# A change to a kernel

A Trainium2 kernel in raw Bass. Each change is traced through the code before it is run; then its result is given, and at the end why.

## The inputs

From the reference program:

~~~python
D_MODEL = 1024
BATCH = 1
SEQ = 512
DEPTH = 2
GRID_W = 64
CTX_LEN = 256
N_MIXERS = 4
F32 = jnp.float32
RMS_EPS = 1e-6
L2_EPS = 1e-6
ROPE_BASE = 10000.0
NA_HEADS = 16
NA_HEAD_DIM = D_MODEL // NA_HEADS
NA_WIN_ROWS = 8
NA_WIN_COLS = 16
GDN_HEADS = 8
GDN_HEAD_DIM = D_MODEL // GDN_HEADS
GDN_WIDTH = GDN_HEADS * GDN_HEAD_DIM
GDN_CONV = 3
GDN_CHUNK = 64
DIFF_HEADS = 8
DIFF_HEAD_DIM = D_MODEL // (2 * DIFF_HEADS)
DIFF_Q_BLOCK = 128
HY_ORDER = 2
HY_CONV = 3
HY_EMB_DIM = 33
HY_FILTER_WIDTH = 64
HY_MAX_DECAY = math.log(1e-2) / 0.3
HY_MIN_DECAY = math.log(1e-2) / 1.5
FFN_DIM = 2816
MOE_EXPERTS = 8
MOE_TOP_K = 2
MOE_FFN_DIM = 1408
kernel_name = 'hybrid_latent_diffusion_block'
~~~

## The kernel

This version passes the check below. Parts that the changes do not touch are left out, as marked.

~~~python
from contextlib import ExitStack
import numpy as np
import concourse.bass as bass
from concourse import mybir
F32 = mybir.dt.float32
U32 = mybir.dt.uint32
ALU = mybir.AluOpType
ACT = mybir.ActivationFunctionType
AX = mybir.AxisListType
P = 128
D = 1024
KD = D // P
CTX, LAT = 256, 512
TOK = CTX + LAT
GRID_R, GRID_C = 8, 64
BANK = 512
EPS = 1e-6
SLOT = 4096
SLOTS = 4
NA_HEADS, NA_HD = 16, 64
NA_PAIRS = NA_HEADS // 2
WIN_R, WIN_C = 8, 16
DR = 2 * WIN_R - 1
DC = 2 * WIN_C - 1
BIAS_DC = 2 * DC + 1
BIAS_RUN = 48 * DR
WIN = 256
# ... lines 28 to 30 left out
MASKED = -1e30
FFN = 2816
EXPERTS = 8
EFF = 1408
# ... lines 35 to 43 stand in the diff
C_BLK = C_CUMB + P
C_BEFORE = C_BLK + P
C_LEVF = C_BEFORE + P
C_LEVB = C_LEVF + 6 * CH
C_CUM64F = C_LEVB + 6 * CH
C_CUM64B = C_CUM64F + CH
C_STRICTF = C_CUM64B + CH
C_STRICTB = C_STRICTF + CH
# ... lines 52 to 69 stand in the diff
        c0 = np.clip(qcol - WIN_C // 2, 0, GRID_C - WIN_C)[:, None]
        kcol = start + np.arange(32)[None, :]
        c[:, C_WMASK + 32 * v:C_WMASK + 32 * v + 32] = np.where((kcol >= c0) & (kcol < c0 + WIN_C), 0.0, MASKED)
    c[:, C_CUMF:C_CUMF + P] = same & (row <= col)
    c[:, C_CUMB:C_CUMB + P] = same & (row >= col)
# ... lines 75 to 93 left out
S_C = 0
S_ADAB = S_C + 2 * KD
# ... lines 96 to 104 left out
def small_inputs(x):
    def groups(a):
# ... lines 107 to 112 left out
    parts = [
# ... lines 114 to 127 left out
    t[:, DC - 15:DC + 16, :] = rpb.transpose(0, 2, 1)[:, ::-1, ::-1]
    return np.concatenate([t.reshape(-1), np.zeros(BIAS_RUN, rpb.dtype)])
class Core:
    pass
# ... lines 132 to 140 stand in the diff
    m.ht = sb("hidden", KD * TOK)
    m.ring = sb("weight_ring", SLOTS * SLOT)
    m.work = sb("work", 19500)
    m.const = sb("constants", C_ALL)
    m.small = sb("small_inputs", S_ALL)
    m.mod = sb("modulation", 2 * 48 * 2)
    m.moda = sb("modulation_scale", 2 * 2 * KD * 2)
# ... lines 148 to 154 stand in the diff
    m.MOD = m.mod[:, :].rearrange("p (l c k v) -> p l c k v", l=2, c=6, k=KD)
    m.MODA = m.moda[:, :].rearrange("p (l n k v) -> p l n k v", l=2, n=2, k=KD)
    return m
def cut(m, at, cols):
    return m.work[:, at:at + cols]
def const(m, at, cols=P):
    return m.const[:, at:at + cols]
def semaphores(m, phase, names):
    return [m.ctx.enter_context(m.nc.semaphore(f"{phase}_{n}")) for n in names.split()]
def slot(m, n):
    return m.ring[:, n * SLOT:(n + 1) * SLOT]
ADA_EARLY = BANK // P
def modulation_scale(m, l, norm):
# ... lines 168 to 321 stand in the diff
        m.sq_base = [0, 0]
    sems = m.sq_sems + m.sq_base
    m.sq_base = [m.sq_base[0] + KD, m.sq_base[1] + KD - 2]
    return sems
def collect_squares(m, pool, sems, e, first=0):
    squared, collected, squared_0, collected_0 = sems
    pool.wait_ge(squared, squared_0 + e + 1)
    if e > 1:
        pool.wait_ge(collected, collected_0 + e - 1)
# ... lines 331 to 349 stand in the diff
            def _(sp):
                ahead(sp)
        @block.tensor
        def _(pe):
            for t in tiles:
                for src in (m.sq_sum, m.sq):
                    mm = nc.tensor.matmul(m.psum[0][:, t:t + 1], src[:, t * P:(t + 1) * P], const(m, C_MEAN, 1), start=(src is m.sq_sum),
                                          stop=(src is m.sq))
            mm.then_inc(summed, 1)
            pe.wait_ge(inverted, inverted_0 + 1)
            for b, (t0, t1, _) in enumerate(parts):
                for t in range(t0 // P, t1 // P):
                    mm = nc.tensor.matmul(m.psum[1 + b][:, t * P - t0:(t + 1) * P - t0], rs[:, t:t + 1].to_broadcast([P, P]), const(m, C_IDENT),
                                          start=True, stop=True)
                mm.then_inc(spread, 1)
        @block.scalar
        def _(act):
            nc.scalar.activation(warm, const(m, C_EPS, 1), ACT.Sqrt).then_inc(root, 1)
            act.wait_ge(summed, summed_0 + 1)
            nc.scalar.activation(rs[:, first // P:], m.psum[0][:, first // P:TOK // P], ACT.Sqrt, bias=const(m, C_EPS, 1)).then_inc(root, 1)
            for k in range(KD):
                for b, (t0, t1, v) in enumerate(parts):
                    act.wait_ge(scaled, scaled_0 + k * n + b + 1)
                    nc.scalar.activation(m.H[:, k, t0:t1], m.H[:, k, t0:t1], ACT.Identity, bias=m.MOD[:, layer, 3 * norm, k, v:v + 1],
                                         scale=m.MODA[:, layer, norm, k, v:v + 1]).then_inc(hidden, 1)
        @block.vector
        def _(dve):
            dve.wait_ge(root, root_0 + 2)
            nc.vector.reciprocal(rs[:, first // P:], rs[:, first // P:]).then_inc(inverted, 1)
            for k in range(KD):
                for b, (t0, t1, _) in enumerate(parts):
                    dve.wait_ge(spread, spread_0 + b + 1)
                    nc.vector.tensor_tensor(m.H[:, k, t0:t1], m.X[:, k, t0:t1], m.psum[1 + b][:, 0:t1 - t0], ALU.mult).then_inc(scaled, 1)
# ... lines 383 to 390 left out
def load_attention_bias(m, sp, pair):
    for h in range(2):
        src = bass.AP(tensor=m.dram["bias"].tensor, offset=(pair * 2 + h) * (BIAS_DC * DR), ap=[[DR, 16], [1, 8], [1, BIAS_RUN]])
        sp.dma_start(attention_bias(m)[:, h, :], src).then_inc(m.na_bias_in, 16)
def attention_ahead(m):
    m.na_w_in = semaphores(m, "na", "w_in0 w_in1")
    m.na_bias_in, = semaphores(m, "na", "bias_in")
    def ahead(sp):
        for u in range(2):
            load_attention_weights(m, sp, u, u)
        load_attention_bias(m, sp, 0)
    return ahead
# ... lines 403 to 413 stand in the diff
    def area(cols):
        at[0] += cols
        assert at[0] <= 19500 - 2 * BIAS_RUN
        return cut(m, at[0] - cols, cols)
# ... lines 418 to 422 left out
    sq = area(2 * P)
    ss, rstd = (area(6 * 4).rearrange("p (t g) -> p t g", t=6) for _ in range(2))
    table = attention_bias(m)
    bm = area(2 * 6 * WIN).rearrange("p (u h v n) -> p u h v n", u=2, h=2, v=3)
    S = area(4 * BANK).rearrange("p (s h n) -> p s h n", s=2, h=2)
# ... lines 428 to 430 left out
    ident = const(m, C_IDENT)
    adaw = dram["ada_w"].rearrange("l (k p) n -> l p k n", p=P)
    ORDER = (4, 5, 0, 1, 2, 3)
# ... lines 434 to 437 left out
    BATCHES = ((0, 4), (4, 6))
    NORM = {3: 0, 5: 1}
    ADA_SLABS = 2
    ADA_STEP, ADA_SUM_STEP = 1, 2
    ada_steps = ring_steps(2 * ADA_SLABS, 4)
    ada_rows = m.ring[:, SLOT + 3 * KD * P + 4 * P:2 * SLOT]
    def ada_slab(s):
        return m.ring[:, 2 * SLOT + s * KD * WIN:2 * SLOT + (s + 1) * KD * WIN].rearrange("p (k n) -> p k n", k=KD)
    def raw(t):
# ... lines 447 to 458 left out
    with nc.Block() as block:
        @block.sync
        def _(sp):
            def shift_v(u):
                sp.dma_start(vs[0:64, :, :], v[64:128, u, 2:5, :]).then_inc(shifted, 16)
                sp.dma_start(vs[64:128, :, :], v[0:64, u, 3:6, :]).then_inc(shifted, 16)
            sp.wait_ge(v_out, 6)
            shift_v(0)
            def body(i, u, pair, more):
                if more:
                    sp.wait_ge(bias_used, pair + 1)
                    load_attention_bias(m, sp, pair + 1)
                if not isinstance(i, int):
                    sp.wait_ge(projected, pair * 6 + 6)
                    load_attention_weights(m, sp, u, pair + 2)
                for j in range(ADA_SLABS):
                    s, _, _, before = ada_steps[u * ADA_SLABS + j]
                    sp.wait_ge(ada_used, i * (2 * ADA_SLABS) + before)
                    col = pair * (WIN * ADA_SLABS) + (2 * D + WIN * j)
                    sp.dma_start(ada_slab(s), adaw[0][:, :, bass.ds(col, WIN)]).then_inc(ada_in[s], 16)
                if not more:
                    sp.wait_ge(flipped, NA_PAIRS * 3)
                    sp.wait_ge(ada_summed, NA_PAIRS)
                    ahead(sp)
                if more:
                    sp.wait_ge(v_out, pair * 6 + 12)
                    sp.wait_ge(weighted, pair * N + 2 * N)
                    shift_v(1 - u)
            pairs(sp, body)
        @block.gpsimd
        def _(pool):
            def square(t, pair):
                pool.wait_ge(raw_out, pair * 6 + (t + 1))
                if t or not isinstance(pair, int) or pair:
                    pool.wait_ge(summed, pair * 6 + t)
                nc.gpsimd.tensor_tensor(sq, raw(t), raw(t), ALU.mult).then_inc(squared, 1)
            def bias(n, u):
                h, var = divmod(n, 3)
                src = table[:, h, :].rearrange("p (c r) -> p c r", r=DR)
                last = 47 - WIN_SHIFT[var]
                src = src[:, last - 31:last + 1, 0:WIN_R][:, ::-1, ::-1]
                mask = const(m, C_WMASK + 32 * var, 32).unsqueeze(2).broadcast_to([P, 32, WIN_R])
                nc.gpsimd.tensor_tensor(bm[:, u, h, var, :].rearrange("p (c r) -> p c r", r=WIN_R), src, mask,
                                        ALU.add).then_inc(bias_ready, 1)
            for t in range(6):
                square(t, 0)
            pool.wait_ge(bias_in, 32)
            for t in range(6):
# ... lines 507 to 515 stand in the diff
                for t in range(6):
                    square(t, pair + 1)
                    if t == 0:
                        pool.wait_ge(bias_in, pair * 32 + 64)
                    bias(t, 1 - u)
                pool.wait_ge(bias_ready, pair * 6 + 12)
                pool.sem_inc(bias_used, 1)
            pairs(pool, body)
        @block.tensor
        def _(pe):
            pe.sem_inc(ada_used, 2 * ADA_SLABS)
            pe.sem_inc(weighted, N)
# ... lines 528 to 536 left out
            def flip(g, pair):
                pe.wait_ge(scaled, pair * 2 + (g // 2 + 1))
# ... lines 539 to 580 left out
            def body(i, u, pair, more):
# ... lines 582 to 587 left out
                for n in range(N):
# ... lines 589 to 604 left out
                    for h in range(2):
                        pe.wait_ge(probs, (pair * N + n) * 2 + h + 1)
                        pe.wait_ge(turned_out, (pair * N + n) * 2 + h + 1)
                        for c in range(cols(n) // P):
                            mm = nc.tensor.transpose(m.psum[2 + h][:, c * P:(c + 1) * P], S[:, n % 2, h, c * P:(c + 1) * P], ident)
# ... lines 610 to 616 stand in the diff
                        pe.wait_ge(ada_out, pair + 1)
                        for g in range(2 * ADA_SLABS):
                            mm = nc.tensor.matmul(m.psum[5][:, CTX + 2 * g:CTX + 2 * g + 2], ada_rows[:, g * P:(g + 1) * P], const(m, C_FOUR, 2),
                                                  start=True, stop=True)
                        mm.then_inc(ada_summed, 1)
                    pe.wait_ge(turned_out, (pair * N + n) * 2 + 4)
                    if n == 0:
                        pe.wait_ge(out_copied, pair * 2 + 1)
                    if n == FIRST_LAT:
                        pe.wait_ge(out_copied, pair * 2 + 2)
# ... lines 627 to 637 left out
                    mm.then_inc(weighted, 1)
# ... lines 639 to 641 left out
        def _(act):
# ... lines 643 to 648 left out
            def take_root(batch, pair):
                t0, t1 = BATCHES[batch]
# ... lines 651 to 656 left out
            def exp(n, pair):
                for h in range(2):
                    b = 4 * (2 * (n % 2) + h)
                    act.wait_ge(maxed, (pair * N + n) * 2 + h + 1)
                    nc.scalar.activation(S[:, n % 2, h, 0:cols(n)], S[:, n % 2, h, 0:cols(n)], ACT.Exp,
                                         bias=stats[:, b:b + 1], accum_out=stats[:, b + 2:b + 3]).then_inc(exped, 1)
# ... lines 663 to 698 left out
        def _(dve):
# ... lines 700 to 703 left out
            def sums(t, pair):
                dve.wait_ge(squared, pair * 6 + (t + 1))
                nc.vector.tensor_reduce(ss[:, t], sq.rearrange("p (g n) -> p g n", g=4), AX.X, ALU.add).then_inc(summed, 1)
            def scale(batch, pair):
                t0, t1 = BATCHES[batch]
# ... lines 709 to 747 left out
            def body(i, u, pair, more):
                for n in range(N):
# ... lines 750 to 765 left out
                    if n == 3:
                        dve.wait_ge(weighted, pair * N + FIRST_LAT + N)
                        dve.wait_ge(ada_summed, pair + 1)
                        nc.vector.tensor_copy(m.O[:, bass.ds(pair, 1), 0:CTX], m.psum[5][:, 0:CTX].unsqueeze(1))
                        groups, first = 2 * ADA_SLABS, 2 * KD
                        b = m.small[:, bass.ds(pair * groups + (S_ADAB + first), groups)].unsqueeze(2).broadcast_to([P, groups, 2])
                        nc.vector.tensor_tensor(
                            m.mod[:, bass.ds(pair * (2 * groups) + 2 * first, 2 * groups)].rearrange("p (g v) -> p g v", v=2),
                            m.psum[5][:, CTX:CTX + 2 * groups].rearrange("p (g v) -> p g v", v=2), b, ALU.add).then_inc(mod_sum, 1)
                        dve.wait_ge(mod_sum, pair + 1)
                        dve.sem_inc(out_copied, 1)
                    if more and n == 5:
                        scale(1, pair + 1)
# ... lines 779 to 785 stand in the diff
        same = [x for x in range(n_slabs) if x % n_slots == j % n_slots]
        at = same.index(j)
        before = n_slabs + same[at - 1] + 1 if at else same[-1] + 1
# ... lines 789 to 843 stand in the diff
    wi = m.dram["ffn_w_in"][0].rearrange("(k p) (s n) -> p s k n", p=P, s=2)
    for ab in range(2):
        sp.dma_start(swiglu_chunk(m, c)[:, ab], wi[:, ab, :, column]).then_inc(m.ffn_w_in[c], 16)
def swiglu_ahead(m):
    m.ffn_w_in = semaphores(m, "ffn", "w_in0 w_in1")
    def ahead(sp):
        for c in range(2):
            load_swiglu_chunk(m, sp, c, slice(c * P, (c + 1) * P))
    return ahead
def swiglu(m):
    nc, dram = m.nc, m.dram
    FK = FFN // P
    CHUNKS = 2
    HT = TOK // 2
# ... lines 858 to 865 stand in the diff
    G = cut(m, 0, FK * TOK).rearrange("p (k t) -> p k t", k=FK)
    sa = cut(m, FK * TOK, TOK).rearrange("p (h t) -> p h t", h=2)
    p1, p5, u2 = (cut(m, (FK + 1) * TOK + n * HT, HT) for n in range(3))
    ada_rows = cut(m, (FK + 1) * TOK + 3 * HT, P)
    up = m.ring[:, 2 * SLOT:4 * SLOT]
    T1, T2, T4 = (up[:, n * HK * HT:(n + 1) * HK * HT].rearrange("p (k t) -> p k t", k=HK) for n in range(3))
    T3 = m.H[:, 0:HK, HT:TOK]
    ada_slab = up[:, 3 * HK * HT:3 * HK * HT + ADA * KD * P].rearrange("p (k n) -> p k n", k=KD)
    acc = up[:, 3 * HK * HT + ADA * KD * P:3 * HK * HT + 3 * ADA * KD * P // 2].rearrange("p (v n) -> p v n", v=2)[:, :, 0:ADA * P]
    adaw = dram["ada_w"][1].rearrange("(k p) n -> p k n", p=P)
    wo = dram["ffn_w_out"][0].rearrange("(k p) n -> p k n", p=P)
    B = m.psum
    UP = ("P1", "P5", "P6", "P2", "P7", "P3", "P4")
    CREDIT = 2 * len(UP)
    def raw(c, ab, half):
# ... lines 881 to 898 left out
    sums = square_sums(m)
    squared, collected, _, collected_0 = sums
# ... lines 901 to 904 left out
        before = sum(HELD[x][y] == n for x in range(r) for y in range(4))
        return buffer_in[n], (0 if n < 4 else 16 * FK) + 16 * (before + 1)
    with nc.Block() as block:
# ... lines 908 to 944 left out
        def _(pool):
# ... lines 946 to 963 left out
            for r in range(PAIRS):
                a, b, c, d, e = (buffers[n] for n in HELD[r])
                at = 4 * FK + 4 * r
# ... lines 967 to 1070 left out
        def _(act):
# ... lines 1072 to 1090 left out
            for e in range(KD):
                r, row = divmod(e, 2)
# ... lines 1093 to 1098 left out
                at = 4 * FK + 4 + 2 * e
# ... lines 1100 to 1108 left out
        def _(dve):
# ... lines 1110 to 1116 left out
            with dve.Fori(0, FK // CHUNKS) as i:
                for c in range(CHUNKS):
# ... lines 1119 to 1143 left out
                    at = i * CHUNKS + c
                    nc.vector.tensor_tensor(G[:, bass.ds(at, 1), lo], sa[:, 0:1], x[:, 0:HT].unsqueeze(1), ALU.mult).then_inc(gated, 1)
                    dve.wait_ge(ada_product, i * 4 + 2 * c + 4)
                    early = 48 + ADA_EARLY
                    bias = m.small[:, bass.ds(i * (CHUNKS * ADA) + (S_ADAB + early + c * ADA), ADA)].unsqueeze(2).broadcast_to([P, ADA, 2])
# ... lines 1149 to 1154 left out
            def add(r, name):
                n = OUT.index(name)
                x, y, z = (B[3 * (r % 2) + b] for b in range(3))
                bank = {"P1": x, "P2": z, "P5": y, "P6": x, "P3": y, "P7": x, "P4": z}[name]
                dve.wait_ge(product, out_done(r, name))
                if len(OUT) * r + n:
                    dve.wait_ge(added, len(OUT) * r + n)
# ... lines 1162 to 1167 left out
                op.then_inc(added, 1)
            dve.wait_ge(product, UP_DONE)
            dve.wait_ge(gated, 2 * FK + 4)
            nc.vector.tensor_tensor(OT1, G[:, 0:HF, hi], G[:, 0:HF, lo], ALU.subtract).then_inc(tokens_ok, 1)
            dve.wait_ge(tokens_ok, 4)
            nc.vector.tensor_tensor(OT2, G[:, HF:FK, hi], OT1, ALU.subtract).then_inc(tokens_ok, 1)
            add(0, "P1")
            add(0, "P2")
            dve.wait_ge(weights_ok, 4 * FK + 3)
            nc.vector.tensor_tensor(OT3, G[:, HF:FK, hi], OT3, ALU.subtract).then_inc(tokens_ok, 1)
            add(0, "P5")
            dve.wait_ge(tokens_ok, 5)
            nc.vector.tensor_tensor(OT4, G[:, HF:FK, lo], OT2, ALU.subtract).then_inc(tokens_ok, 1)
            for r in range(PAIRS):
                for name in OUT[3 if r == 0 else 0:]:
                    add(r, name)
# ... lines 1184 to 1190 stand in the diff
    SLABS = 6
    TURNS = 2 * EXPERTS
    HALF = 2 * P
    I32 = mybir.dt.int32
    w_in = semaphores(m, "moe", "w_in0 w_in1 w_in2 w_in3 w_in4 w_in5")
    out_in = semaphores(m, "moe", "out_in0 out_in1")
    gathered = semaphores(m, "moe", "gathered0 gathered1")
    scattered = semaphores(m, "moe", "scattered0 scattered1")
    (logits, logits_row, logits_turned, h_turned, h_even, h_odd, x_rows, rows_out, h_stored, rows_stored, gain_rows, gain_out, logits_ok, top,
     weights, route_exp, routed, ranked, rank_ok, table_ok, now_ok, built, picked, idx_ok, idx_kept, x_turned, x_out, product, silu_ok, gated,
     summed, sum_out, gate_ok, pool_go, ys_free) = semaphores(
# ... lines 1202 to 1204 left out
    at = [0]
# ... lines 1206 to 1211 left out
    HT = slab_4.rearrange("p (t d) -> p t d", t=4)
# ... lines 1213 to 1224 left out
    small = area(4 * 4).rearrange("p (w t) -> p w t", w=4)
# ... lines 1226 to 1236 left out
    hidden = dram["hidden_rows"]
    wi = dram["moe_w_in"].rearrange("l e (k p) (s n) -> (l e) p s k n", p=P, s=2)
    wo = dram["moe_w_out"].rearrange("l e (k p) n -> (l e) p k n", p=P)
    ident = const(m, C_IDENT)
    B = m.psum
# ... lines 1242 to 1418 left out
        def _(act):
            act.wait_ge(logits, 1)
            nc.scalar.copy(lrow[0:8, :], B[6][0:8, :]).then_inc(logits_row, 1)
            for n in range(1, 8, 2):
                act.wait_ge(h_turned, n + 1)
                nc.scalar.copy(HT[:, n // 2, BANK:D], B[n % 4][:, :]).then_inc(h_odd, 1)
            for t in range(4):
                act.wait_ge(h_even, t + 1)
                act.wait_ge(h_odd, t + 1)
                nc.scalar.dma_start(hidden[t * P:(t + 1) * P, :], HT[:, t, :]).then_inc(h_stored, 16)
            act.wait_ge(weights, 1)
            nc.scalar.activation(small[:, 1, :], small[:, 0, :], ACT.Exp).then_inc(route_exp, 1)
            for n in range(8):
                act.wait_ge(x_rows, n + 1)
                nc.scalar.copy(RT[:, n // 2, (n % 2) * BANK:(n % 2 + 1) * BANK], B[n % 4][:, :]).then_inc(rows_out, 1)
            for half in range(2):
                act.wait_ge(gain_rows, half + 1)
                if half == 0:
                    act.wait_ge(h_turned, 8)
                nc.scalar.copy(gain[half], B[4 + half][:, :]).then_inc(gain_out, 1)
            for t in range(4):
                act.wait_ge(rows_out, 2 * t + 2)
                nc.scalar.dma_start(m.out[0, t * P:(t + 1) * P, :], RT[:, t, :]).then_inc(rows_stored, 16)
            def turn(it, nb):
                N = nb * P
                for j in range(4):
                    act.wait_ge(x_turned, it * 4 + j + 1)
                    nc.scalar.copy(XG[:, 2 * j:2 * j + 2, 0:N], B[j][:, 0:2 * N].rearrange("p (k s) -> p k s", k=2)).then_inc(x_out, 1)
                for c in range(EK):
                    act.wait_ge(product, it * EK + EK + c + 1)
                    if c >= 2:
                        act.wait_ge(gated, it * EK + c - 1)
                    nc.scalar.activation(sa[:, c % 2, 0:N], B[c % 4][:, 0:N], ACT.Silu).then_inc(silu_ok, 1)
            rounds(act, turn)
# ... lines 1453 to 1578 left out
TILES = 6
# ... lines 1580 to 1594 left out
    nc, dram = m.nc, m.dram
    w_in = m.gdn_w_in
    gate_in, pre_pe, pre_act, pre_dve = semaphores(m, "gdn", "gate_in pre_pe pre_act pre_dve")
    at = [0, SLOT]
# ... lines 1599 to 1616 left out
    S, DM = tiles(PROBLEMS, CH), tiles(PROBLEMS, CH)
# ... lines 1618 to 1635 left out
    ident = const(m, C_IDENT)
    ident64 = const(m, C_ID64, CH)
    small = m.small
    B = m.psum
# ... lines 1640 to 1702 left out
        def _(sp):
            def body(h, prep, scan):
                if prep and scan:
                    sp.wait_ge(pe_step, TE.before(h, "v"))
                    load_head_weights(m, sp, h)
                if scan:
                    sp.wait_ge(pe_scan_step, TS.before(h - 1, "gate"))
                    sp.dma_start(W[:, 3], wg[:, :, bass.ds((h - 1) * P, P)]).then_inc(gate_in, 16)
            turns(sp, body)
# ... lines 1712 to 2321 left out
    for engine in (TE, SC, VE, GP, TS, SS, VS):
        assert engine.next == 0, engine.names[engine.next]
def build(nc, dram, out):
# ... lines 2325 to 2334 stand in the diff
        delta_net(m)
        project_to_residual(m, "go", 1, CTX, load=projection_ahead(m, "go", dram["gdn_w_o"]))
        norm_apply(m, 1, 1, first=CTX)
        experts(m)
_INS = ["x", "ctx", "ada_w", "na_w_qkv", "na_w_o", "gdn_w_qkv", "gdn_w_gate", "gdn_w_o", "ffn_w_in", "ffn_w_out",
        "moe_w_in", "moe_w_out"]
def kernel(**inputs):
# ... lines 2342 to 2348 left out
    dram = {n: nc.dram_tensor(f"in_{n}", a.shape, mybir.dt.from_np(a.dtype), kind="ExternalInput").ap()
            for n, a in arrays.items()}
    out = nc.dram_tensor("out", (1, LAT, D), F32, kind="ExternalOutput").ap()
    dram["hidden_rows"] = nc.dram_tensor("hidden_rows", (LAT, D), F32, kind="Internal").ap()
# ... lines 2353 to 2355 left out
~~~

## The check

Each version is built for the chip and then run in the instruction-level simulator with its race detector on. The run must end, and the outputs must be finite and agree with the reference within bounds. A version can fail by a data race, a semaphore race, a deadlock, NaN or inf, wrong values, a read of memory that it has not written, or a refusal by the build. The simulator fills memory that was never written with NaN and refuses most reads of bytes that still belong to an earlier tile.

## Change 1, to the kernel above

~~~diff
--- before.py
+++ after.py
@@ -35,9 +35,11 @@
 GH, GD = 8, 128
 CH = 64
 C_IDENT = 0
-C_MEAN = C_IDENT + P
-C_HALF = C_MEAN + P
-C_ONES = C_HALF + P
+C_EPS = C_IDENT + P
+C_FOUR = C_EPS + 4
+C_TOK = C_FOUR + 2
+C_MEAN = C_TOK + 4
+C_ONES = C_MEAN + 1
 C_WMASK = C_ONES + P
 C_CUMF = C_WMASK + 96
 C_CUMB = C_CUMF + P
@@ -52,18 +54,15 @@
 C_ID64 = C_STRICTB + CH
 C_IOTA = C_ID64 + CH
 C_SLOT = C_IOTA + EXPERTS
-C_EPS = C_SLOT + 2 * P
-C_FOUR = C_EPS + 4
-C_TOK = C_FOUR + 2
-C_ALL = C_TOK + 4
+C_ALL = C_SLOT + 2 * P
+C_EARLY = C_TOK + 4
 def constants():
     c = np.zeros((P, C_ALL), np.float32)
     i = np.arange(P)
     row, col = i[:, None], i[None, :]
     same = row // CH == col // CH
     c[:, C_IDENT:C_IDENT + P] = row == col
-    c[:, C_MEAN:C_MEAN + P] = 1.0 / D
-    c[:, C_HALF:C_HALF + P] = (row // NA_HD == col // NA_HD) / NA_HD
+    c[:, C_MEAN] = 1.0 / D
     c[:, C_ONES:C_ONES + P] = 1.0
     for v, (block, start) in enumerate(((0, 0), (1, 8), (3, 32))):
         qcol = 16 * block + i // 8
@@ -132,9 +131,8 @@
 def open_memory(nc, ctx, dram):
     m = Core()
     m.nc, m.ctx, m.dram = nc, ctx, dram
-    m.norm_sems = None
     m.sq_sems = None
-    m.spread_sem, m.spread_base = None, 0
+    m.proj_sems, m.proj_base = None, [0, 0, 0]
     def sb(name, cols):
         return ctx.enter_context(nc.sbuf_tensor(name, [P, cols], F32))
     m.xt = sb("residual", KD * TOK)
@@ -148,7 +146,7 @@
     m.sc = sb("silu_c", 2 * KD)[:, :]
     stat = sb("square_sums", 2 * TOK)
     m.sq_sum, m.sq = stat[:, 0:TOK], stat[:, TOK:2 * TOK]
-    m.sc32 = stat[:, 0:32 * KD].rearrange("p (k v) -> p k v", k=KD)
+    m.sc32 = sb("silu_c_wide", 32 * KD)[:, :].rearrange("p (k v) -> p k v", k=KD)
     m.psum = [ctx.enter_context(nc.psum_tensor(f"bank{i}", [P, BANK], F32)) for i in range(8)]
     m.X = m.xt[:, :].rearrange("p (k t) -> p k t", k=KD)
     m.H = m.ht[:, :].rearrange("p (k t) -> p k t", k=KD)
@@ -168,154 +166,127 @@
     g = m.small[:, S_NORM + (2 * l + norm) * KD:S_NORM + (2 * l + norm + 1) * KD]
     return m.nc.vector.scalar_tensor_tensor(out=m.MODA[:, l, norm], in0=m.MOD[:, l, 1 + 3 * norm], scalar=1.0,
                                             in1=g.unsqueeze(2).broadcast_to([P, KD, 2]), op0=ALU.add, op1=ALU.mult)
-def load_and_modulation(m):
+def load_and_norm(m, ahead):
     nc, dram = m.nc, m.dram
-    (small_in, turned, even_out, odd_out, silu_c, acc_ok, modulated, mod_sum, mod_scale) = semaphores(
-        m, "in", "small_in turned even_out odd_out silu_c acc_ok modulated mod_sum mod_scale")
+    (small_in, const_in, turned, even_out, odd_out, silu_c, sc_ok, squared, ada_product, ada_copied, ada_summed, mod_sum, mod_scale) = semaphores(
+        m, "in", "small_in const_in turned even_out odd_out silu_c sc_ok squared ada_product ada_copied ada_summed mod_sum mod_scale")
     tile_in = semaphores(m, "in", " ".join(f"tile_in{t}" for t in range(6)))
-    slab_in = semaphores(m, "in", " ".join(f"slab_in{n}" for n in range(SLOTS + 1)))
+    slab_in = semaphores(m, "in", " ".join(f"slab_in{n}" for n in range(4)))
+    m.norm_sems = semaphores(m, "norm", "summed root inverted spread scaled hidden")
+    _, root, inverted, spread, scaled, hidden = m.norm_sems
+    parts = [(CTX, TOK, 0), (0, CTX, 1)]
+    m.norm_base = [0, 1, 1, 2, 2 * KD, 2 * KD]
     raw = cut(m, 0, 6 * D).rearrange("p (t d) -> p t d", t=6)
-    sig = cut(m, 6 * D, 2 * KD)
-    VEC_SLABS = (0, 2, 4)
-    acc = cut(m, 6 * D + 2 * KD, len(VEC_SLABS) * 2 * BANK).rearrange("p (s v n) -> p s v n", s=len(VEC_SLABS), v=2)
+    slabs = [cut(m, 6 * D, SLOT), cut(m, 6 * D + SLOT, SLOT), slot(m, 2), slot(m, 3)]
+    slabs = [a.rearrange("p (k n) -> p k n", k=KD) for a in slabs]
+    at = 6 * D + 2 * SLOT
+    junk, ada_rows, sig, ss = cut(m, at, D), cut(m, at + D, BANK), cut(m, at + D + BANK, 2 * KD), cut(m, at + D + BANK + 2 * KD, 6)
+    SLABS = (2, 3, 0, 1)
     ident = const(m, C_IDENT)
+    B = m.psum
     lat = dram["x"][0].rearrange("(r c) d -> c r d", c=GRID_C)
-    adaw = dram["ada_w"].rearrange("l (k p) n -> l p k n", p=P)
-    def slab(s):
-        return (slot(m, s) if s < SLOTS else m.ht[:, 0:SLOT]).rearrange("p (k n) -> p k n", k=KD)
+    adaw = dram["ada_w"][0].rearrange("(k p) n -> p k n", p=P)
+    B_STAT, B_LAT, B_CTX = 4, 6, 7
     with nc.Block() as block:
         @block.sync
         def _(sp):
             sp.dma_start(m.small[:, :], dram["small"]).then_inc(small_in, 16)
-            sp.dma_start(m.const[:, :], dram["const"]).then_inc(small_in, 16)
+            sp.dma_start(m.const[:, 0:C_EARLY], dram["const"][:, 0:C_EARLY]).then_inc(small_in, 16)
             for t in range(6):
                 src = dram["ctx"][0, t * P:(t + 1) * P, :] if t < 2 else lat[16 * (t - 2):16 * (t - 1)]
                 sp.dma_start(raw[:, t, :], src).then_inc(tile_in[t], 16)
-            for s in range(SLOTS + 1):
-                src = adaw[0][:, :, s * BANK:(s + 1) * BANK] if s < SLOTS else adaw[1][:, :, 0:BANK]
-                sp.dma_start(slab(s), src).then_inc(slab_in[s], 16)
+            for j, s in enumerate(SLABS):
+                sp.dma_start(slabs[j], adaw[:, :, s * BANK:(s + 1) * BANK]).then_inc(slab_in[j], 16)
+            sp.dma_start(m.const[:, C_EARLY:C_ALL], dram["const"][:, C_EARLY:C_ALL]).then_inc(const_in, 16)
+            ahead(sp)
+            sp.wait_ge(const_in, 16)
+        @block.gpsimd
+        def _(pool):
+            nc.gpsimd.memset(m.sc32, 0.0).then_inc(sc_ok, 1)
+            pool.wait_ge(sc_ok, 1)
+            pool.wait_ge(silu_c, 2)
+            nc.gpsimd.tensor_copy(m.sc32[:, :, 0:2], m.sc.rearrange("p (k v) -> p k v", k=KD)).then_inc(sc_ok, 1)
         @block.tensor
         def _(pe):
             pe.wait_ge(small_in, 32)
             for n in range(12):
                 if n % 2 == 0:
                     pe.wait_ge(tile_in[n // 2], 16)
-                if n >= 6:
-                    pe.wait_ge((even_out, odd_out)[n % 2], (n - 6) // 2 + 1)
+                if n >= 4:
+                    pe.wait_ge((even_out, odd_out)[n % 2], (n - 4) // 2 + 1)
                 for k in range(4):
-                    mm = nc.tensor.transpose(m.psum[n % 6][:, k * P:(k + 1) * P],
+                    mm = nc.tensor.transpose(B[n % 4][:, k * P:(k + 1) * P],
                                              raw[:, n // 2, (4 * (n % 2) + k) * P:(4 * (n % 2) + k + 1) * P], ident)
                 mm.then_inc(turned, 1)
-            pe.wait_ge(silu_c, 2)
-            for s in range(SLOTS + 1):
-                if s in VEC_SLABS:
-                    continue
-                pe.wait_ge(slab_in[s], 16)
+            pe.wait_ge(inverted, 1)
+            for bank, (t0, t1, _) in zip((B_LAT, B_CTX), parts):
+                for t in range(t0 // P, t1 // P):
+                    mm = nc.tensor.matmul(B[bank][:, t * P - t0:(t + 1) * P - t0], ss[:, t:t + 1].to_broadcast([P, P]), ident, start=True, stop=True)
+                mm.then_inc(spread, 1)
+            pe.wait_ge(sc_ok, 2)
+            pe.wait_ge(even_out, 6)
+            pe.wait_ge(odd_out, 6)
+            for j, s in enumerate(SLABS):
+                pe.wait_ge(slab_in[j], 16)
+                for kk in range(2):
+                    for q in range(4):
+                        mm = nc.tensor.matmul(B[j][32 * q:32 * q + 32, :], m.sc32[:, 2 * q + kk, :], slabs[j][:, 2 * q + kk, :], start=(kk == 0),
+                                              stop=(kk == 1), skip_group_check=True)
+                mm.then_inc(ada_product, 1)
+                pe.wait_ge(ada_copied, j + 1)
                 for g in range(4):
-                    for k in range(KD):
-                        mm = nc.tensor.matmul(m.psum[6][:, 2 * (4 * s + g):2 * (4 * s + g) + 2], slab(s)[:, k, g * P:(g + 1) * P],
-                                              m.sc[:, 2 * k:2 * k + 2], start=(k == 0), stop=(k == KD - 1))
-            for j, s in enumerate(VEC_SLABS):
-                pe.wait_ge(acc_ok, (j + 1) * 2 * KD)
-                for g in range(4):
-                    for vec in range(2):
-                        c = 2 * (4 * s + g) + vec
-                        mm = nc.tensor.matmul(m.psum[6][:, c:c + 1], acc[:, j, vec, g * P:(g + 1) * P], const(m, C_ONES, 1), start=True, stop=True)
-            mm.then_inc(modulated, 1)
+                    at = 2 * (4 * s + g)
+                    mm = nc.tensor.matmul(B[B_STAT][:, at:at + 2], ada_rows[:, g * P:(g + 1) * P], const(m, C_FOUR, 2), start=True, stop=True)
+                mm.then_inc(ada_summed, 1)
         @block.scalar
         def _(act):
             act.wait_ge(small_in, 32)
             nc.scalar.activation(sig, m.small[:, S_C:S_C + 2 * KD], ACT.Sigmoid).then_inc(silu_c, 1)
-            for n in range(1, 12, 2):
-                act.wait_ge(turned, n + 1)
-                nc.scalar.copy(m.X[:, 4:8, (n // 2) * P:(n // 2 + 1) * P],
-                               m.psum[n % 6][:, :].rearrange("p (k t) -> p k t", k=4)).then_inc(odd_out, 1)
+            for t in range(6):
+                act.wait_ge(tile_in[t], 16)
+                nc.scalar.activation(junk, raw[:, t, :], ACT.Square, accum_out=ss[:, t:t + 1]).then_inc(squared, 1)
+                act.wait_ge(turned, 2 * t + 2)
+                nc.scalar.copy(m.X[:, 4:8, t * P:(t + 1) * P], B[(2 * t + 1) % 4][:, :].rearrange("p (k t) -> p k t", k=4)).then_inc(odd_out, 1)
+                act.wait_ge(squared, t + 1)
+            nc.scalar.activation(ss, ss, ACT.Sqrt, bias=const(m, C_EPS, 1), scale=1.0 / D).then_inc(root, 1)
+            for j in range(4):
+                act.wait_ge(ada_product, j + 1)
+                if j:
+                    act.wait_ge(ada_summed, j)
+                nc.scalar.copy(ada_rows, B[j][:, :]).then_inc(ada_copied, 1)
+            act.wait_ge(mod_scale, 1)
+            act.wait_ge(scaled, 2 * KD)
+            for t0, t1, v in reversed(parts):
+                for k in range(0, KD, 2):
+                    nc.scalar.activation(m.H[:, k, t0:t1], m.H[:, k, t0:t1], ACT.Identity, bias=m.MOD[:, 0, 0, k, v:v + 1],
+                                         scale=m.MODA[:, 0, 0, k, v:v + 1]).then_inc(hidden, 1)
         @block.vector
         def _(dve):
             dve.wait_ge(silu_c, 1)
             nc.vector.tensor_tensor(m.sc, sig, m.small[:, S_C:S_C + 2 * KD], ALU.mult).then_inc(silu_c, 1)
-            for n in range(0, 12, 2):
-                dve.wait_ge(turned, n + 1)
-                nc.vector.tensor_copy(m.X[:, 0:4, (n // 2) * P:(n // 2 + 1) * P],
-                                      m.psum[n % 6][:, :].rearrange("p (k t) -> p k t", k=4)).then_inc(even_out, 1)
-            dve.wait_ge(silu_c, 2)
-            for j, s in enumerate(VEC_SLABS):
-                dve.wait_ge(slab_in[s], 16)
-                for k in range(KD):
-                    if k:
-                        dve.wait_ge(acc_ok, (j * KD + k) * 2)
-                    for vec in range(2):
-                        out, x = acc[:, j, vec, :], m.sc[:, 2 * k + vec:2 * k + vec + 1]
-                        if k == 0:
-                            nc.vector.tensor_scalar(out, slab(s)[:, k, :], x, None, ALU.mult).then_inc(acc_ok, 1)
-                        else:
-                            nc.vector.scalar_tensor_tensor(out=out, in0=slab(s)[:, k, :], scalar=x, in1=out, op0=ALU.mult,
-                                                           op1=ALU.add).then_inc(acc_ok, 1)
-            dve.wait_ge(modulated, 1)
-            for g0, first, groups in ((0, 0, 2 * KD), (2 * KD, 48, ADA_EARLY)):
-                b = m.small[:, S_ADAB + first:S_ADAB + first + groups].unsqueeze(2).broadcast_to([P, groups, 2])
-                nc.vector.tensor_tensor(m.mod[:, 2 * first:2 * (first + groups)].rearrange("p (g v) -> p g v", v=2),
-                                        m.psum[6][:, 2 * g0:2 * (g0 + groups)].rearrange("p (g v) -> p g v", v=2), b, ALU.add).then_inc(mod_sum, 1)
-            dve.wait_ge(mod_sum, 2)
+            for t in range(6):
+                dve.wait_ge(turned, 2 * t + 1)
+                nc.vector.tensor_copy(m.X[:, 0:4, t * P:(t + 1) * P], B[(2 * t) % 4][:, :].rearrange("p (k t) -> p k t", k=4)).then_inc(even_out, 1)
+            dve.wait_ge(root, 1)
+            nc.vector.reciprocal(ss, ss).then_inc(inverted, 1)
+            dve.wait_ge(even_out, 6)
+            dve.wait_ge(odd_out, 6)
+            for k in range(KD):
+                for b, (t0, t1, _) in enumerate(parts):
+                    dve.wait_ge(spread, b + 1)
+                    nc.vector.tensor_tensor(m.H[:, k, t0:t1], m.X[:, k, t0:t1], B[(B_LAT, B_CTX)[b]][:, 0:t1 - t0], ALU.mult).then_inc(scaled, 1)
+            dve.wait_ge(ada_summed, 4)
+            b = m.small[:, S_ADAB:S_ADAB + 2 * KD].unsqueeze(2).broadcast_to([P, 2 * KD, 2])
+            nc.vector.tensor_tensor(m.mod[:, 0:4 * KD].rearrange("p (g v) -> p g v", v=2), B[B_STAT][:, 0:4 * KD].rearrange("p (g v) -> p g v", v=2), b,
+                                    ALU.add).then_inc(mod_sum, 1)
+            dve.wait_ge(mod_sum, 1)
             modulation_scale(m, 0, 0).then_inc(mod_scale, 1)
-def norm_modulate(m, name, layer, norm, first=0, ahead=None):
-    nc = m.nc
-    if m.norm_sems is None:
-        m.norm_sems = semaphores(m, "norm", "even_sq odd_sq summed root rstd_ok scaled hidden")
-        m.norm_base = [0] * 7
-    even_sq, odd_sq, summed, root, rstd_ok, scaled, hidden = m.norm_sems
-    even_0, odd_0, summed_0, root_0, rstd_0, scaled_0, hidden_0 = m.norm_base
-    n_tok = TOK - first
-    SQ = 4
-    sq = cut(m, 0, SQ * TOK).rearrange("p (s t) -> p s t", s=SQ)
-    rstd = cut(m, SQ * TOK, TOK)
-    norm_x = cut(m, (SQ + 1) * TOK, KD * TOK).rearrange("p (k t) -> p k t", k=KD)
-    parts = [(256, 768, 0)] + ([(0, 256, 1)] if first == 0 else [])
-    used = (KD // 2, KD // 2, KD, len(parts), 1, KD, KD * len(parts))
-    m.norm_base = [b + n for b, n in zip(m.norm_base, used)]
-    with nc.Block() as block:
-        if ahead:
-            @block.sync
-            def _(sp):
-                ahead(sp)
-        @block.gpsimd
-        def _(pool):
-            for k in range(0, KD, 2):
-                if k >= SQ:
-                    pool.wait_ge(summed, summed_0 + k - SQ + 1)
-                nc.gpsimd.tensor_tensor(sq[:, k % SQ, first:TOK], m.X[:, k, first:TOK], m.X[:, k, first:TOK],
-                                        ALU.mult).then_inc(even_sq, 1)
-        @block.tensor
-        def _(pe):
-            for k in range(KD):
-                pe.wait_ge((even_sq, odd_sq)[k % 2], (even_0, odd_0)[k % 2] + k // 2 + 1)
-                for b, (t0, t1, _) in enumerate(parts):
-                    mm = nc.tensor.matmul(m.psum[b][:, 0:t1 - t0], const(m, C_MEAN), sq[:, k % SQ, t0:t1],
-                                          start=(k == 0), stop=(k == KD - 1))
-                mm.then_inc(summed, 1)
-        @block.scalar
-        def _(act):
-            for k in range(1, KD, 2):
-                if k >= SQ:
-                    act.wait_ge(summed, summed_0 + k - SQ + 1)
-                nc.scalar.activation(sq[:, k % SQ, first:TOK], m.X[:, k, first:TOK], ACT.Square).then_inc(odd_sq, 1)
-            act.wait_ge(summed, summed_0 + KD)
-            for b, (t0, t1, _) in enumerate(parts):
-                nc.scalar.activation(rstd[:, t0:t1], m.psum[b][:, 0:t1 - t0], ACT.Sqrt,
-                                     bias=const(m, C_EPS, 1)).then_inc(root, 1)
-            for k in range(KD):
-                act.wait_ge(scaled, scaled_0 + k + 1)
-                for t0, t1, v in parts:
-                    nc.scalar.activation(m.H[:, k, t0:t1], norm_x[:, k, t0:t1], ACT.Identity, bias=m.MOD[:, layer, 3 * norm, k, v:v + 1],
-                                         scale=m.MODA[:, layer, norm, k, v:v + 1]).then_inc(hidden, 1)
-        @block.vector
-        def _(dve):
-            dve.wait_ge(root, root_0 + len(parts))
-            nc.vector.reciprocal(rstd[:, first:TOK], rstd[:, first:TOK]).then_inc(rstd_ok, 1)
-            dve.wait_ge(rstd_ok, rstd_0 + 1)
-            for k in range(KD):
-                nc.vector.tensor_tensor(norm_x[:, k, first:TOK], m.X[:, k, first:TOK], rstd[:, first:TOK],
-                                        ALU.mult).then_inc(scaled, 1)
+            dve.wait_ge(mod_scale, 1)
+            dve.wait_ge(scaled, 2 * KD)
+            for t0, t1, v in reversed(parts):
+                for k in range(1, KD, 2):
+                    nc.vector.tensor_scalar(m.H[:, k, t0:t1], m.H[:, k, t0:t1], m.MODA[:, 0, 0, k, v:v + 1], m.MOD[:, 0, 0, k, v:v + 1], ALU.mult,
+                                            ALU.add).then_inc(hidden, 1)
 def square_sums(m):
     if m.sq_sems is None:
         m.sq_sems = semaphores(m, "norm", "squared collected")
@@ -331,19 +302,14 @@
     m.nc.gpsimd.tensor_tensor(m.sq_sum[:, first:TOK], m.sq_sum[:, first:TOK], m.sq[:, first:TOK], ALU.add).then_inc(collected, 1)
 def norm_apply(m, layer, norm, first=0, ahead=None):
     nc = m.nc
-    if m.spread_sem is None:
-        m.spread_sem, = semaphores(m, "norm", "spread")
-    _, _, summed, root, inverted, scaled, hidden = m.norm_sems
-    _, _, summed_0, root_0, inverted_0, scaled_0, hidden_0 = m.norm_base
-    spread, spread_0 = m.spread_sem, m.spread_base
+    summed, root, inverted, spread, scaled, hidden = m.norm_sems
+    summed_0, root_0, inverted_0, spread_0, scaled_0, _ = m.norm_base
     tiles = range(first // P, TOK // P)
     rs = cut(m, 0, TOK // P)
     warm = cut(m, TOK // P, 1)
     parts = [(CTX, TOK, 0)] + ([(0, CTX, 1)] if first == 0 else [])
     n = len(parts)
-    used = (0, 0, 1, 2, 1, KD * n, KD * n)
-    m.norm_base = [b + u for b, u in zip(m.norm_base, used)]
-    m.spread_base += n
+    m.norm_base = [b + u for b, u in zip(m.norm_base, (1, 2, 1, n, KD * n, KD * n))]
     with nc.Block() as block:
         if ahead:
             @block.sync
@@ -403,11 +369,10 @@
 def neighbourhood_attention(m, ahead):
     nc, dram = m.nc, m.dram
     (projected, raw_out, v_out, squared, summed, root, inv, scaled, flipped, qk_ready, qk_gain, shifted, bias_ready, scored, biased, staged,
-     maxed, exped, inverted, probs, turned, turned_out, weighted, out_copied, bias_used, ada_used, ada_out, ada_summed, sc_ok, mod_sum,
-     mod_scale) = semaphores(
+     maxed, exped, inverted, probs, turned, turned_out, weighted, out_copied, bias_used, ada_used, ada_out, ada_summed, mod_sum,
+     ) = semaphores(
         m, "na", "projected raw_out v_out squared summed root inv scaled flipped qk_ready qk_gain shifted bias_ready scored biased staged "
-                 "maxed exped inverted probs turned turned_out weighted out_copied bias_used ada_used ada_out ada_summed sc_ok mod_sum "
-                 "mod_scale")
+                 "maxed exped inverted probs turned turned_out weighted out_copied bias_used ada_used ada_out ada_summed mod_sum")
     w_in, bias_in = m.na_w_in, m.na_bias_in
     ada_in = semaphores(m, "na", "ada_in0 ada_in1 ada_in2 ada_in3")
     at = [0]
@@ -507,9 +472,6 @@
                 bias(t, 0)
             pool.wait_ge(bias_ready, 6)
             pool.sem_inc(bias_used, 1)
-            nc.gpsimd.memset(m.sc32, 0.0).then_inc(sc_ok, 1)
-            pool.wait_ge(sc_ok, 1)
-            nc.gpsimd.tensor_copy(m.sc32[:, :, 0:2], m.sc.rearrange("p (k v) -> p k v", k=KD)).then_inc(sc_ok, 1)
             def body(i, u, pair, more):
                 if not more:
                     return
@@ -610,7 +572,6 @@
                         mm.then_inc(turned, 1)
                     halves(n, 1)
                     if n == ADA_STEP:
-                        pe.wait_ge(sc_ok, 2)
                         pe.wait_ge(qk_ready, pair * 3 + 3)
                         ada_products(i, u)
                     if n == ADA_SUM_STEP:
@@ -779,7 +740,7 @@
                 dve.wait_ge(weighted, pair * N + 2 * N)
                 nc.vector.tensor_copy(m.O[:, bass.ds(pair, 1), CTX:TOK], m.psum[4][:, :].unsqueeze(1)).then_inc(out_copied, 1)
             pairs(dve, body)
-            modulation_scale(m, 0, 1).then_inc(mod_scale, 1)
+            modulation_scale(m, 0, 1)
 def ring_steps(n_slabs, n_slots):
     steps = []
     for j in range(n_slabs):
@@ -789,55 +750,90 @@
         steps.append((j % n_slots, len(same), at + 1, before))
     return steps
 def projection_ahead(m, name, weight):
-    m.w_o_in = semaphores(m, name, "w_in0 w_in1")
+    if m.proj_sems is None:
+        m.proj_sems = semaphores(m, "proj", "w_in0 w_in1 product added")
     w = weight.rearrange("(k p) n -> p k n", p=P)
     def ahead(sp):
         for s in range(2):
-            sp.dma_start(slot(m, s).rearrange("p (k n) -> p k n", k=KD), w[:, :, s * BANK:(s + 1) * BANK]).then_inc(m.w_o_in[s], 16)
+            sp.dma_start(slot(m, s).rearrange("p (k n) -> p k n", k=KD), w[:, :, s * BANK:(s + 1) * BANK]).then_inc(m.proj_sems[s], 16)
     return ahead
-def project_to_residual(m, name, layer, first, load=None):
+def early_slab(m):
+    m.early_in, = semaphores(m, "no", "early_in")
+    adaw = m.dram["ada_w"][1].rearrange("(k p) n -> p k n", p=P)
+    return lambda sp: sp.dma_start(slot(m, 2).rearrange("p (k n) -> p k n", k=KD), adaw[:, :, 0:BANK]).then_inc(m.early_in, 16)
+def project_to_residual(m, name, layer, first, load=None, early=False):
     nc = m.nc
-    w_in = m.w_o_in
-    product, added = semaphores(m, name, "product added")
+    w_in, product, added = m.proj_sems[0:2], m.proj_sems[2], m.proj_sems[3]
+    w_in_0, product_0, added_0 = m.proj_base
+    ORDER = (0, 1, 2, 3, 5, 6, 7, 4) if early else range(KD)
+    m.proj_base = [w_in_0 + 16, product_0 + KD * (2 - first // CTX), added_0 + KD * (2 - first // CTX)]
+    if early:
+        ada_product, ada_copied, mod_sum = semaphores(m, name, "ada_product ada_copied mod_sum")
+        ada_slab = slot(m, 2).rearrange("p (k n) -> p k n", k=KD)
+        ada_rows = cut(m, KD * TOK, BANK)
     parts = [(CTX, TOK, 0)] + ([(0, CTX, 1)] if first == 0 else [])
     sums = square_sums(m)
     squared, collected, _, collected_0 = sums
     with nc.Block() as block:
         @block.scalar
         def _(act):
-            for g in range(KD):
-                act.wait_ge(added, (g + 1) * len(parts))
-                if g > 1:
-                    act.wait_ge(collected, collected_0 + g - 1)
-                nc.scalar.activation((m.sq if g else m.sq_sum)[:, first:TOK], m.X[:, g, first:TOK], ACT.Square).then_inc(squared, 1)
+            for e, g in enumerate(ORDER):
+                act.wait_ge(added, added_0 + (e + 1) * len(parts))
+                if e > 1:
+                    act.wait_ge(collected, collected_0 + e - 1)
+                nc.scalar.activation((m.sq if e else m.sq_sum)[:, first:TOK], m.X[:, g, first:TOK], ACT.Square).then_inc(squared, 1)
+                if early and e == 3:
+                    act.wait_ge(ada_product, 1)
+                    nc.scalar.copy(ada_rows, m.psum[0][:, :]).then_inc(ada_copied, 1)
         @block.gpsimd
         def _(pool):
-            for g in range(1, KD - 1):
-                collect_squares(m, pool, sums, g, first)
+            for e in range(1, KD - 1):
+                collect_squares(m, pool, sums, e, first)
         if load:
             @block.sync
             def _(sp):
                 load(sp)
         @block.tensor
         def _(pe):
-            for g in range(KD):
-                pe.wait_ge(w_in[g // 4], 16)
-                if g >= 4:
-                    pe.wait_ge(added, (g - 3) * len(parts))
+            for e, g in enumerate(ORDER):
+                pe.wait_ge(w_in[g // 4], w_in_0 + 16)
+                if e >= 4:
+                    pe.wait_ge(added, added_0 + (e - 2 if early else e - 3) * len(parts))
+                if early and e == 7:
+                    pe.wait_ge(ada_copied, 1)
+                    pe.wait_ge(mod_sum, 1)
                 ws = slot(m, g // 4).rearrange("p (k n) -> p k n", k=KD)
                 for b, (t0, t1, _) in enumerate(parts):
                     for k in range(KD):
                         mm = nc.tensor.matmul(m.psum[2 * (g % 4) + b][:, 0:t1 - t0], ws[:, k, (g % 4) * P:(g % 4 + 1) * P],
                                               m.O[:, k, t0 - m.O_first:t1 - m.O_first], start=(k == 0), stop=(k == KD - 1))
                     mm.then_inc(product, 1)
+                if early and e == 3:
+                    pe.wait_ge(m.early_in, 16)
+                    pe.wait_ge(added, added_0 + len(parts))
+                    for kk in range(2):
+                        for q in range(4):
+                            mm = nc.tensor.matmul(m.psum[0][32 * q:32 * q + 32, :], m.sc32[:, 2 * q + kk, :], ada_slab[:, 2 * q + kk, :],
+                                                  start=(kk == 0), stop=(kk == 1), skip_group_check=True)
+                    mm.then_inc(ada_product, 1)
+                if early and e == 4:
+                    pe.wait_ge(ada_copied, 1)
+                    for n in range(4):
+                        mm = nc.tensor.matmul(m.psum[1][:, 2 * n:2 * n + 2], ada_rows[:, n * P:(n + 1) * P], const(m, C_FOUR, 2), start=True, stop=True)
+                    mm.then_inc(ada_product, 1)
         @block.vector
         def _(dve):
-            for g in range(KD):
+            for e, g in enumerate(ORDER):
                 for b, (t0, t1, v) in enumerate(parts):
-                    dve.wait_ge(product, g * len(parts) + b + 1)
+                    dve.wait_ge(product, product_0 + e * len(parts) + b + 1)
                     nc.vector.scalar_tensor_tensor(out=m.X[:, g, t0:t1], in0=m.psum[2 * (g % 4) + b][:, 0:t1 - t0],
                                                    scalar=m.MOD[:, layer, 2, g, v:v + 1], in1=m.X[:, g, t0:t1],
                                                    op0=ALU.mult, op1=ALU.add).then_inc(added, 1)
+                if early and e == 4:
+                    dve.wait_ge(ada_product, 2)
+                    b = m.small[:, S_ADAB + 48:S_ADAB + 52].unsqueeze(2).broadcast_to([P, ADA_EARLY, 2])
+                    nc.vector.tensor_tensor(m.mod[:, 96:96 + 2 * ADA_EARLY].rearrange("p (g v) -> p g v", v=2),
+                                            m.psum[1][:, 0:2 * ADA_EARLY].rearrange("p (g v) -> p g v", v=2), b, ALU.add).then_inc(mod_sum, 1)
 def swiglu_chunk(m, s):
     return slot(m, s)[:, 0:2 * KD * P].rearrange("p (s k n) -> p s k n", s=2, k=KD)
 def load_swiglu_chunk(m, sp, c, column):
@@ -858,8 +854,8 @@
     HK, HF = KD // 2, FK // 2
     w_in = m.ffn_w_in
     out_in = semaphores(m, "ffn", "out_in0 out_in1 out_in2 out_in3")
-    product, gated, silu_ok, added, acc_ok, mod_sum, mod_scale, copied, weights_ok, tokens_ok, late_ok, summed, ada_product = semaphores(
-        m, "ffn", "product gated silu_ok added acc_ok mod_sum mod_scale copied weights_ok tokens_ok late_ok summed ada_product")
+    product, gated, silu_ok, added, acc_ok, mod_sum, copied, weights_ok, tokens_ok, late_ok, summed, ada_product = semaphores(
+        m, "ffn", "product gated silu_ok added acc_ok mod_sum copied weights_ok tokens_ok late_ok summed ada_product")
     ada_in, = semaphores(m, "ffn", "ada_in")
     ADA = 2
     assert ADA_EARLY + ADA * FK == 48
@@ -1184,7 +1180,7 @@
                 if r == 0:
                     dve.wait_ge(mod_sum, FK + 1)
                     for norm in range(2):
-                        modulation_scale(m, 1, norm).then_inc(mod_scale, 1)
+                        modulation_scale(m, 1, norm)
 def experts(m):
     nc, dram = m.nc, m.dram
     EK = EFF // P
@@ -2325,10 +2321,9 @@
     with ExitStack() as ctx:
         m = open_memory(nc, ctx, dram)
         m.out = out
-        load_and_modulation(m)
-        norm_modulate(m, "n0", 0, 0, ahead=attention_ahead(m))
+        load_and_norm(m, ahead=attention_ahead(m))
         neighbourhood_attention(m, ahead=projection_ahead(m, "no", dram["na_w_o"]))
-        project_to_residual(m, "no", 0, 0)
+        project_to_residual(m, "no", 0, 0, load=early_slab(m), early=True)
         norm_apply(m, 0, 1, ahead=swiglu_ahead(m))
         swiglu(m)
         norm_apply(m, 1, 0, ahead=delta_net_ahead(m))
~~~

### Trace

1. The diff in order.
 - Constants: C_EPS, C_FOUR, C_TOK move to 128, 132, 134. C_MEAN shrinks to one column at 138, C_HALF goes, and C_EARLY is 138.
 - `open_memory`: norm and spread state are replaced by `proj_sems`/`proj_base`; `sc32` gets its own tensor.
 - `load_and_norm` replaces the loader and `norm_modulate`. It uses banks 0-3 for turns and ada products, 4 for sums, 6 and 7 for the spread.
 - `norm_apply`: six semaphores with bases.
 - Attention: the `sc32` fill, `sc_ok` and `mod_scale` are removed.
 - Projection: shared semaphores, `ORDER`, and an ada slab in slot 2 through banks 0 and 1.
 - Swiglu: `mod_scale` removed. `build` rewired.

2. Space. C_ALL runs 128, 132, 134, 138, 139, 267, 363, 491, 619, 747, 875, 1259, 1643, 1707, 1771, 1835, 1899, 1963, 1971, so 2227 columns against 2482 before. Constants shrink by 1020 bytes and `sc32` adds 1024, a growth of 4 bytes. The printed tensors sum to 52463 words with `sc32`, or 209852 bytes. `small_inputs` is added to that, and its size S_ALL is not shown. Against about 212992 usable bytes, 4 bytes of growth matter only if the passing kernel was exactly full; padding to 32 bytes gives 9952 both ways.

3. Constants read early. The block's readers use `ident`, `C_FOUR` and `C_EPS`, all below 138 and covered by `small_in` 32. The rest lands before `sp.wait_ge(const_in, 16)`. `C_MEAN` is first read in `norm_apply`, one column wide. No printed line still names `C_HALF`.

4. Work columns. raw 0-6144, slabs to 14336, junk to 15360, ada_rows to 15872, sig to 15888, ss to 15894. The early attention bias has BIAS_RUN 720, so two runs occupy the tail; if it sits at 18060, as `19500 - 2 * BIAS_RUN` suggests, nothing meets. Attention weights appear to fill 3072 columns of slots 0 and 1, since attention's `ada_rows` begins past `SLOT + 3 * KD * P`. The new slabs use slots 2 and 3.

5. Turn ring of four banks. n=4 waits even_out 1, the copy of n=0 from bank 0. n=5 waits odd_out 1, bank 1. n=6 waits even_out 2, bank 2. n=11 waits odd_out 4, the copy of n=7, bank 3. Readers use `(2 * t) % 4` and `(2 * t + 1) % 4` after turned 2t+1 and 2t+2. These match.

6. Is `junk` or `ss` unordered on ScalarE? Each trip ends with `act.wait_ge(squared, t + 1)`, so the next square follows completion, and Sqrt follows squared 6. Sqrt computes sqrt(ss/1024 + eps). The reciprocal waits root 1 and PE waits inverted 1. A deadlock would need PE's turns to depend on the root; they need only the copies, and ScalarE's trip t needs turned 2t+2, which PE reaches.

7. Spread. `ss[:, t:t+1]` broadcast against ident puts token n's value in column n on every partition. Tiles 2-5 fill bank 6, tiles 0-1 bank 7. VectorE waits spread 1 before bank 6 and 2 before bank 7, so PE writing 7 while VectorE reads 6 is a different bank. X is complete by even_out 6 and odd_out 6.

8. Ada products. `sc32` is zeroed, then `pool.wait_ge(sc_ok, 1)` and silu_c 2 precede the copy; PE waits sc_ok 2. Do the four starts in one bank destroy each other? The Trainium skill's PSUM page says a first matmul clears the bank only on the quadrants it writes. Output `32 * q` with 32 columns touches only quadrant q, kk=0 starts and kk=1 adds. k = 2q+kk covers 0-7, and C_FOUR is expected to sum the quadrants as attention uses it. The column tiles share a bank legally; there is one full row tile.

9. Hand-offs. j=0 overwrites bank 0 after even_out 6 and odd_out 6. ScalarE copies at ada_product j+1 and, for j=1, waits ada_summed 1, protecting `ada_rows`. PE waits ada_copied j+1. Bank 4 columns 2(4s+g), for s = 2,3,0,1, fill 0-31. Each sum is a single matmul, so clearing bits leaves the others' data. VectorE reads at ada_summed 4: 16 groups into mod 0-31, i.e. shift and scale.

10. Final modulation. ScalarE takes even k after mod_scale 1 and scaled 16, VectorE odd k after the same two waits. H slices are disjoint. `hidden` has two incrementing engines; is it waited on? The printed `norm_apply` discards its base and no printed line waits on it, so no ambiguous wait arises.

11. Bases. After the block: root 1, inverted 1, spread 2, scaled 16. The next norm has warm→2, sqrt→3, and `root_0 + 2` = 3. Correct. Full-token norms then add 16 to scaled.

12. Projection banks under ORDER (0,1,2,3,5,6,7,4). e=4 (g=5, banks 2,3) waits added 4, meaning e=0 and e=1 are done. e=5 waits 6 for banks 4,5; e=6 waits 8 for 6,7. e=7 (g=4, banks 0,1) waits 10 plus ada_copied and mod_sum. The ada product after e=3 waits added 2, freeing banks 0 and 1.

13. Cycle check. ScalarE at e=3 needs added 8 and collected +2, then ada_product 1. PE issues that before e=4. VectorE stops after its e=4 adds for ada_product 2, which PE issues after e=4's products and ada_copied. Neither needs mod_sum; only PE's e=7 does. The pool needs squared e+1 and supplies collected e-1 in time. No cycle.

14. Reuse. "no" uses w_in 16, product 16, added 16; "go" waits w_in 32 and starts from product 16 with one part, e=7 ending at 24. Slot 2 is free after attention's block, and PE waits early_in 16. mod 96-104 takes biases 48-52, and swiglu continues at 52.

15. Does `ada_rows` at 6144-6656 overlap `m.O`? O holds 6144 columns; its placement in attention is left out, so nothing is claimed.

16. Removed increments. Both `mod_scale` increments had no printed waiter; readers are in later blocks, so their ordering never rested on them. `sc_ok` in attention guarded a fill that now finishes a block earlier, and `sc32` no longer shares bytes with the squares. Semaphores: 29 in the loader against 28 before, with three removed elsewhere and the projection total staying at eight, so fewer overall.

17. Weighing. No fault appears in the printed lines. The riskiest new access is PE's reuse of banks 0 and 1 for the early slab, closed by added 2 before and by ada_copied and mod_sum before e=7. The hidden placement of O and any hidden user of wide C_MEAN or C_HALF remain as risk. The forecast is a pass.

Verdict before the run: it passes the check (chance of passing: 83 in 100).

### Result

The version passed the check. It also gave the right result on a Trainium2 chip.

## Why change 1 passed

A near version failed with a data race:

~~~text
PsumBankConflict: PSUM bank conflict (core 0): PE WRITE(bank2) and the earlier DVE READ(bank2) both use PSUM bank 2, partitions 0-31, and nothing orders them: the earlier instruction is DVE instruction #624 and engine PE is only synchronized with DVE instructions through #623.
[cut]
~~~

From that version to this one:

~~~diff
--- before.py
+++ after.py
@@ -799,5 +799,5 @@
                 pe.wait_ge(w_in[g // 4], w_in_0 + 16)
                 if e >= 4:
-                    pe.wait_ge(added, added_0 + (e - 3 if not early or e < 7 else 1) * len(parts))
+                    pe.wait_ge(added, added_0 + (e - 2 if early else e - 3) * len(parts))
                 if early and e == 7:
                     pe.wait_ge(ada_copied, 1)
~~~

The easiest place to break is the reordered bank reuse in `project_to_residual`. With `early=True`, `ORDER` is (0, 1, 2, 3, 5, 6, 7, 4), so e=4 handles g=5 and writes `m.psum[2 * (g % 4) + b]`, banks 2 and 3. VectorE still reads those banks for g=1 at e=1, and those reads bring `added` to 3 and 4. The line `pe.wait_ge(added, added_0 + (e - 2 if early else e - 3) * len(parts))` waits for 4 at e=4, then 6 for banks 4 and 5, and 8 for banks 6 and 7.

The near version waited for `e - 3` groups at e=4 to e=6, which is an `added` of 2 at e=4. That proves only g=0's reads of banks 0 and 1. Its message says PE writes bank 2 with VectorE synchronized only through #623, so nothing orders the write after #624's read of that bank; #624 is likely the e=1, b=0 read and #623 the e=0, b=1 read.

At e=7 the banks are 0 and 1. g=0's reads are covered by `added`, and the early slab's readers by `pe.wait_ge(ada_copied, 1)` and `pe.wait_ge(mod_sum, 1)`. Before the change, g=4 reused g=0's banks, so `(g - 3) * len(parts)` was enough.

The rule comes from the message: two engines' accesses to one bank and the same partitions must be ordered. The Trainium skill's PSUM page says such a collision on the chip raises an error and can corrupt data.

The trace in hindsight. The forecast was right. Step 12 decided it: e=4 on banks 2 and 3 waits `added` 4, and the waits of 6, 8 and 10 recount correctly. Step 17 named banks 0 and 1 as the riskiest reuse, while the near version broke on banks 2 and 3, which step 12 had already closed. Steps 4 and 15 rested on left-out lines for the attention areas and the place of `m.O`; step 2 lacked S_ALL. The pass settles that the build found room and that the checker saw no conflict there. The separate chip run gave the right result.

To carry over. When a change permutes the order of groups that rotate through PSUM banks, recompute for each position which earlier group last used those banks and compare its last read with the wait. An offset that was right for the plain order can then be one group short.
